# Transformer layer: two feed-forward blocks around top-k attention and spatial gating

A Trainium2 kernel in Tile, and a series of changes to it. Each change is traced through the code, then its result is given.

The kernel runs a gated feed-forward block, a mixer and a second feed-forward block over 1024 tokens, with a layer norm after each. Matrix operands are split into float32r hi and lo parts on the scalar and vector engines (some lo parts on GpSimd), and `mm3` sums three products in PSUM. The mixer scores keys with an indexer, finds the 256th largest score of each row from 256 on bit by bit in the generator `topk`, and feeds the resulting mask as `bias` to the softmax; `pump` interleaves that generator with the gating branch. Large tiles other than `act_hi` and `act_lo` share the `page`, `w`, `raw` and `tmp` tags of one SBUF pool, and PSUM is shared out under the tags `one` and `two`. The framework derives the waits for the tiles' data and slots from tile accesses, so the order in which tiles of a tag are first written and last used decides whether every tile gets a slot.

## The inputs

The reference program's inputs, by name, type and shape:

~~~text
x: float32 [1, 1024, 1024]
ffn1_w1: float32 [1, 1024, 2816]
ffn1_w3: float32 [1, 1024, 2816]
ffn1_w2: float32 [1, 2816, 1024]
ln1_g: float32 [1, 1024]
ln1_b: float32 [1, 1024]
w_in: float32 [1, 1024, 1988]
kv_norm_g: float32 [1, 128]
w_uk: float32 [1, 8, 128, 64]
w_uv: float32 [1, 8, 128, 64]
gmlp_ln_g: float32 [1, 512]
gmlp_ln_b: float32 [1, 512]
gmlp_ws: float32 [1, 8, 128, 128]
gmlp_bs: float32 [1, 8, 128]
w_out: float32 [1, 1024, 1024]
ln2_g: float32 [1, 1024]
ln2_b: float32 [1, 1024]
ffn2_w1: float32 [1, 1024, 2816]
ffn2_w3: float32 [1, 1024, 2816]
ffn2_w2: float32 [1, 2816, 1024]
ln3_g: float32 [1, 1024]
ln3_b: float32 [1, 1024]
~~~

## The kernel

This version passes the check below.

~~~python
from contextlib import ExitStack
import concourse.bass as bass
import concourse.tile as tile
from concourse import mybir
from concourse.masks import make_identity
F32 = mybir.dt.float32
F32R = mybir.dt.float32r
I32 = mybir.dt.int32
BF16 = mybir.dt.bfloat16
AF = mybir.ActivationFunctionType
ALU = mybir.AluOpType
AX = mybir.AxisListType
P = 128
T = 1024
D = 1024
KD = D // P
NT = T // P
HALF = 512
DFF = 2816
NF = DFF // P
NH = 8
EPS = 1e-5
BIG = float(2 ** 100)
ALPHA = float(2 ** 0.25)
N_PAGES = 21
N_W = 12
N_RAW = 3
class Net:
    def __init__(self, ctx, nc, tc, ins, out):
        self.nc, self.tc, self.ins, self.out = nc, tc, ins, out
        pool = lambda name, **kw: ctx.enter_context(tc.tile_pool(name=name, **kw))
        self.const = pool("const", bufs=1)
        self.big = pool("big", bufs=1)
        self.work = pool("work", bufs=1)
        self.psum = pool("psum", bufs=1, space=bass.MemoryType.PSUM)
        self.dram = pool("dram", bufs=1, space=bass.MemoryType.DRAM)
        self.n = 0
        self.ident = self.const.tile([P, P], F32, tag="ident", name="ident")
        make_identity(nc, self.ident)
        self.act_hi = self.big.tile([P, NT, KD, P], F32R, tag="ahi", name="act_hi")
        self.act_lo = self.big.tile([P, NT, KD, P], F32R, tag="alo", name="act_lo")
    def name(self, s):
        self.n += 1
        return f"{s}_{self.n}"
    def page(self, s, shape=(P, 1024), dt=F32):
        return self.work.tile(list(shape), dt, tag="page", bufs=N_PAGES, name=self.name(s))
    def wpage(self, s, shape=(P, 1024)):
        return self.work.tile(list(shape), F32R, tag="w", bufs=N_W, name=self.name(s))
    def raw(self, s, shape=(P, 1024)):
        return self.work.tile(list(shape), F32, tag="raw", bufs=N_RAW, name=self.name(s))
    def tmp(self, s, shape=(P, HALF), dt=F32):
        return self.work.tile(list(shape), dt, tag="tmp", bufs=4, name=self.name(s))
    def small(self, s, w):
        return self.work.tile([P, w], F32, tag=f"s{w}", bufs=16 if w == 1 else 6, name=self.name(s))
    def flags(self, n):
        return self.tmp("flags", (P, 1024), BF16)[:, :n]
    def bank(self, s):
        return self.psum.tile([P, HALF], F32, tag="one", bufs=4, name=self.name(s))
    def banks(self, s):
        return self.psum.tile([P, 2 * HALF], F32, tag="two", bufs=2, name=self.name(s))
    def split(self, src, hi, lo, eng=None):
        nc = self.nc
        nc.scalar.activation(hi, src, AF.Copy)
        (eng or nc.vector).tensor_tensor(lo, src, hi.bitcast(F32), ALU.subtract)
    def load_w(self, src, s, shape=(P, 1024), eng=None):
        raw = self.raw(s, shape)
        self.nc.sync.dma_start(raw, src)
        hi, lo = self.wpage(s + "h", shape), self.wpage(s + "l", shape)
        self.split(raw, hi, lo, eng)
        return hi, lo
    def mm3(self, out, a, b, start, stop):
        mm = self.nc.tensor.matmul
        mm(out, a[0], b[0], start=start, stop=False)
        mm(out, a[0], b[1], start=False, stop=False)
        mm(out, a[1], b[0], start=False, stop=stop)
    def act_cols(self, h, k):
        s = slice(4 * h, 4 * h + 4)
        return self.act_hi[:, s, k, :], self.act_lo[:, s, k, :]
    def act_tile(self, t, k):
        return self.act_hi[:, t, k, :], self.act_lo[:, t, k, :]
    def rsqrt(self, y, v, scale, eps):
        V = self.nc.vector
        w = v.shape[-1]
        h, t, i = (self.small("rs", w) for _ in range(3))
        V.tensor_scalar(t, v, float(scale), float(eps), ALU.mult, ALU.add)
        V.tensor_scalar(h, t, -0.5, None, ALU.mult)
        V.tensor_scalar(i.bitcast(I32), t.bitcast(I32), 1, None, ALU.logical_shift_right)
        V.tensor_scalar(y.bitcast(I32), i.bitcast(I32), -1, 0x5F3759DF, ALU.mult, ALU.add)
        for _ in range(3):
            V.tensor_tensor(t, y, y, ALU.mult)
            V.tensor_tensor(t, t, h, ALU.mult)
            V.scalar_tensor_tensor(y, t, 1.5, y, ALU.add, ALU.mult)
    def layernorm(self, dst, src, g, b, spread=False):
        nc, V = self.nc, self.nc.vector
        n = src.shape[-1]
        c = n // HALF
        st = self.small("st", 6 * c)
        for j in range(c):
            V.bn_stats(st[:, 6 * j : 6 * j + 6], src[:, j * HALF : (j + 1) * HALF])
        mv, rs = self.small("mv", 2), self.small("rstd", 1)
        V.bn_aggr(mv, st)
        self.rsqrt(rs, mv[:, 1:2], 1.0, EPS)
        if spread:
            nm = self.small("nm", 1)
            V.scalar_tensor_tensor(nm, mv[:, 0:1], -1.0, rs, ALU.mult, ALU.mult)
            for j in range(c):
                s = slice(j * HALF, (j + 1) * HALF)
                nc.scalar.activation(dst[:, s], src[:, s], AF.Identity, bias=nm, scale=rs)
                nc.gpsimd.tensor_tensor(dst[:, s], dst[:, s], g[:, s], ALU.mult)
                (V if spread == "add" else nc.gpsimd).tensor_tensor(dst[:, s], dst[:, s], b[:, s], ALU.add)
            return
        V.scalar_tensor_tensor(dst, src, mv[:, 0:1], g, ALU.subtract, ALU.mult)
        V.scalar_tensor_tensor(dst, dst, rs, b, ALU.mult, ALU.add)
    def rows(self, name):
        src = self.ins[name]
        n = src.shape[-1]
        t = self.page(name, (P, n))
        self.nc.sync.dma_start(t, src.partition_broadcast(P))
        return t
    def to_act(self, t, src):
        for q in range(2):
            ps = self.bank("tr")
            for j in range(4):
                k = 4 * q + j
                self.nc.tensor.transpose(ps[:, j * P : (j + 1) * P], src[:, k * P : (k + 1) * P], self.ident)
            ps = ps.rearrange("p (k c) -> p k c", k=4)
            self.split(ps, self.act_hi[:, t, 4 * q : 4 * q + 4, :], self.act_lo[:, t, 4 * q : 4 * q + 4, :])
    def ffn(self, w13, w2, begin, load_acc, norm, after):
        nc = self.nc
        G = 2
        NG = NF // G
        L = NG - 1
        W13, W2, H, acc = {}, {}, {}, []
        def load13(f, j):
            W13[f, j] = self.load_w(w13[f, :, j], "w13", (P, KD, P))
        def load2(g):
            for f in range(g * G, g * G + G):
                W2[f] = self.load_w(w2[f], "w2")
        def p1(f, h):
            ps = self.banks("ab")
            for j in range(2):
                o = ps[:, j * HALF : (j + 1) * HALF]
                for k in range(KD):
                    w = W13[f, j]
                    self.mm3(o, (w[0][:, k], w[1][:, k]), self.act_cols(h, k), k == 0, k == KD - 1)
            s = self.tmp("s")
            nc.scalar.activation(s, ps[:, :HALF], AF.Silu)
            nc.vector.tensor_tensor(s, s, ps[:, HALF:], ALU.mult)
            hh = self.page("h", (P, 2, HALF), F32R)
            self.split(s, hh[:, 0], hh[:, 1])
            H[f, h] = hh
        def p2(groups, t):
            h = t // 4
            fs = [f for g in groups for f in range(g * G, g * G + G)]
            tl = slice((t % 4) * P, (t % 4) * P + P)
            for mh in range(2):
                ms = slice(mh * HALF, (mh + 1) * HALF)
                ps = self.bank("y")
                for f in fs:
                    hh, w = H[f, h], W2[f]
                    self.mm3(ps, (hh[:, 0, tl], hh[:, 1, tl]), (w[0][:, ms], w[1][:, ms]), f == fs[0], f == fs[-1])
                nc.vector.scalar_tensor_tensor(acc[t][:, ms], ps, 0.5, acc[t][:, ms], ALU.mult, ALU.add)
        half = lambda h: range(4 * h, 4 * h + 4)
        load13(0, 0)
        begin(0)
        load13(0, 1)
        load13(1, 0)
        load13(1, 1)
        for g in range(L):
            f0 = g * G
            p1(f0, 0)
            if g == 0:
                begin(1)
            p1(f0 + 1, 0)
            if g == 0:
                acc.extend(load_acc())
            for t in half(1) if g else ():
                p2([g - 1], t)
            load2(g)
            p1(f0, 1)
            p1(f0 + 1, 1)
            for f in range(f0 + G, f0 + 2 * G):
                for j in range(2):
                    load13(f, j)
            for t in half(0) if g < L - 1 else ():
                p2([g], t)
        f0 = L * G
        p1(f0, 0)
        p1(f0, 1)
        load2(L)
        p1(f0 + 1, 0)
        for t in half(0):
            p2([L - 1, L], t)
            norm(t, acc[t])
        p1(f0 + 1, 1)
        for t in half(1):
            p2([L - 1, L], t)
            norm(t, acc[t])
            for u in {4: (0, 1), 5: (2,), 6: (3,)}.get(t, ()):
                after(u, acc[u])
        return [lambda t=t: after(t, acc[t]) for t in half(1)]
    def load_x(self, h):
        for k in range(KD):
            r = self.page("xT", (P, HALF))
            self.nc.sync.dma_start(r, self.ins["xT"][k * P : (k + 1) * P, h * HALF : (h + 1) * HALF])
            s = slice(4 * h, 4 * h + 4)
            self.split(r.rearrange("p (t c) -> p t c", t=4), self.act_hi[:, s, k, :], self.act_lo[:, s, k, :])
    def load_acc(self, src):
        acc = []
        for t in range(NT):
            a = self.page("xacc")
            self.nc.sync.dma_start(a, src[t * P : (t + 1) * P, :])
            self.nc.scalar.activation(a, a, AF.Copy, scale=ALPHA)
            acc.append(a)
        return acc
    def mixer_consts(self):
        nc, ins = self.nc, self.ins
        c = self.const
        self.kvg = c.tile([P, P], F32, tag="kvg", name="kvg")
        nc.sync.dma_start(self.kvg, ins["kv_norm_g"].partition_broadcast(P))
        self.bs = c.tile([P, NH], F32, tag="bs", name="bs")
        nc.sync.dma_start(self.bs, ins["bsT"])
        self.wi = c.tile([P, NT, 4], F32, tag="wi", name="wi")
    def gate_consts(self):
        nc, ins = self.nc, self.ins
        raw = self.raw("ws", (P, NH, P))
        nc.sync.dma_start(raw, ins["wsT"])
        nc.gpsimd.affine_select(
            out=raw, in_=raw, pattern=[[0, NH], [1, P]], compare_op=ALU.is_ge, fill=0.0, base=0, channel_multiplier=-1
        )
        self.ws = self.wpage("wsh", (P, NH, P)), self.wpage("wsl", (P, NH, P))
        self.split(raw, *self.ws)
        self.glg = self.page("glg", (P, 2, HALF))
        nc.sync.dma_start(self.glg[:, 0], ins["gmlp_ln_g"].partition_broadcast(P))
        nc.sync.dma_start(self.glg[:, 1], ins["gmlp_ln_b"].partition_broadcast(P))
    def w_uk(self):
        nc, ins = self.nc, self.ins
        raw = self.raw("wuk", (P, NH, P))
        nc.sync.dma_start(raw, ins["w_ukT"])
        nc.scalar.activation(raw, raw, AF.Copy, scale=0.125)
        self.wuk = self.wpage("wukh", (P, NH, P)), self.wpage("wukl", (P, NH, P))
        self.split(raw, *self.wuk)
    def w_uv(self):
        nc = self.nc
        raw = self.raw("wuv", (P, 4, 2, 64))
        nc.sync.dma_start(raw, self.ins["w_uvT"])
        hi, lo = self.wpage("wuvh", (P, 4, 2, P)), self.wpage("wuvl", (P, 4, 2, P))
        nc.gpsimd.memset(hi.bitcast(F32), 0.0)
        nc.gpsimd.memset(lo.bitcast(F32), 0.0)
        for j in range(2):
            s = slice(64 * j, 64 * j + 64)
            self.split(raw[:, :, j], hi[:, :, j, s], lo[:, :, j, s])
        self.wuv = hi, lo
    def load_t(self, i):
        return self.load_w(self.ins["w_inT"][i], "wT", (P, KD, P), self.nc.gpsimd)
    def proj_t(self, w, t0, n):
        ps = self.bank("pT")[:, : n * P]
        for k in range(KD):
            x = self.act_hi[:, t0 : t0 + n, k, :], self.act_lo[:, t0 : t0 + n, k, :]
            self.mm3(ps, (w[0][:, k], w[1][:, k]), x, k == 0, k == KD - 1)
        return ps
    def piece(self, src):
        w = src.shape[-1]
        ws = [self.load_w(src[j], "wN", (P, 2, w), self.nc.gpsimd) for j in range(4)]
        for t in range(NT):
            ps = self.bank("pN")[:, :w]
            for k in range(KD):
                u = ws[k // 2]
                self.mm3(ps, self.act_tile(t, k), (u[0][:, k % 2], u[1][:, k % 2]), k == 0, k == KD - 1)
            yield t, ps
    def stack(self, dst, ps, lo, s):
        nc = self.nc
        for j in range(2):
            r = slice(64 * j, 64 * j + 64)
            nc.scalar.activation(dst[j][r, s], ps[r], AF.Copy)
            nc.vector.tensor_tensor(lo[r, s], ps[r], dst[j][r, s].bitcast(F32), ALU.subtract)
        for j in range(2):
            nc.gpsimd.dma_start(dst[j][64 - 64 * j : 128 - 64 * j, s], lo[64 * j : 64 * j + 64, s])
    def mm2(self, out, a, b):
        self.nc.tensor.matmul(out, a, b[0], start=True, stop=False)
        self.nc.tensor.matmul(out, a, b[1], start=False, stop=True)
    def indexer_operands(self, tail):
        self.ki = self.page("kih", dt=F32R), self.page("kil", dt=F32R)
        self.qi = [self.page("qi", dt=F32R) for _ in range(4)]
        lo = [self.page("qil", dt=F32R) for _ in range(2)]
        ws = [self.load_t(i) for i in (6, 4, 5)]
        for h in range(2):
            for i, w in enumerate(ws):
                t0 = 4 if h else 2 if i else 0
                n = 4 * h + 4 - t0
                ps = self.proj_t(w, t0, n)
                s = slice(t0 * P, (t0 + n) * P)
                if i:
                    self.stack(self.qi[2 * i - 2 : 2 * i], ps, lo[i - 1], s)
                else:
                    self.split(ps, self.ki[0][:, s], self.ki[1][:, s])
            for f in tail if h == 0 else ():
                f()
    def latent(self, craw):
        nc, V = self.nc, self.nc.vector
        ms, rs = self.small("ms", NT), self.small("crs", NT)
        for t in range(NT):
            st, mv = self.small("st", 6), self.small("mv", 2)
            V.bn_stats(st, craw[:, t])
            V.bn_aggr(mv, st)
            V.scalar_tensor_tensor(ms[:, t : t + 1], mv[:, 0:1], mv[:, 0:1], mv[:, 1:2], ALU.mult, ALU.add)
        self.rsqrt(rs, ms, 1.0, EPS)
        for t in range(NT):
            V.scalar_tensor_tensor(craw[:, t], craw[:, t], rs[:, t : t + 1], self.kvg, ALU.mult, ALU.mult)
        self.c = self.page("ch", (P, NT, P), F32R), self.page("cl", (P, NT, P), F32R)
        self.split(craw, *self.c)
        self.cT = self.page("cTh", dt=F32R), self.page("cTl", dt=F32R)
        for q in range(2):
            ps = self.bank("tr")
            for j in range(4):
                nc.tensor.transpose(ps[:, j * P : (j + 1) * P], craw[:, 4 * q + j], self.ident)
            s = slice(q * HALF, (q + 1) * HALF)
            self.split(ps, self.cT[0][:, s], self.cT[1][:, s])
    @staticmethod
    def chunks(s):
        return (1, max(s, 256)) if s <= HALF else (2, s // 2)
    def scores(self, i):
        nc = self.nc
        s = (i + 1) * P
        n, w = self.chunks(s)
        dst = self.score[i]
        tl = slice(i * P, (i + 1) * P)
        for h in range(4):
            ps = self.banks("lg")
            for j in range(n):
                ks = slice(j * w, (j + 1) * w)
                self.mm2(ps[:, j * HALF : j * HALF + w], self.qi[h][:, tl], (self.ki[0][:, ks], self.ki[1][:, ks]))
            rl = self.page("relu")[:, :s]
            view = ps.rearrange("p (j c) -> p j c", j=2)[:, :n, :w]
            nc.scalar.activation(rl.rearrange("p (j c) -> p j c", j=n), view, AF.Relu)
            wi = self.wi[:, i, h : h + 1]
            if h == 0:
                nc.vector.tensor_scalar(dst, rl, wi, None, ALU.mult)
            else:
                nc.vector.scalar_tensor_tensor(dst, rl, wi, dst, ALU.mult, ALU.add)
        nc.gpsimd.affine_select(
            out=dst[:, i * P :], in_=dst[:, i * P :], pattern=[[-1, P]], compare_op=ALU.is_ge, fill=-3.0e38, base=0, channel_multiplier=1
        )
    def topk(self, blocks, n_act):
        nc, V = self.nc, self.nc.vector
        w = len(blocks)
        tag = f"tk{blocks[0]}"
        val, fa, fb, d, m, thr, fn, need = (self.const.tile([P, w], F32, tag=f"{tag}{n}", name=f"{tag}{n}") for n in range(8))
        di, mi, fni = d.bitcast(I32), m.bitcast(I32), fn.bitcast(I32)
        for j, i in enumerate(blocks):
            nc.gpsimd.memset(thr[:, j : j + 1], float((i + 1) * P - (512 if j < n_act else 256)))
        def below(f, j):
            s = self.score[blocks[j]]
            V.tensor_scalar(self.flags(s.shape[-1]), s, f, None, ALU.is_lt, ALU.add, accum_out=val[:, j : j + 1])
        def count(f):
            for j, i in enumerate(blocks):
                fj = 0.0 if f is None else f[:, j : j + 1]
                if j < n_act:
                    s = self.score[i]
                    out = self.flags(s.shape[-1])
                    nc.scalar.activation(out, s, AF.Sign, bias=fj, scale=-1.0, accum_out=val[:, j : j + 1])
                else:
                    below(fj, j)
            V.tensor_tensor(di, val, thr, ALU.is_gt)
        count(None)
        V.tensor_scalar(mi, di, -1.0, None, ALU.mult)
        V.tensor_scalar(fa.bitcast(I32), mi, 1 << 30, None, ALU.bitwise_xor)
        yield
        for b in range(30, -1, -1):
            V.tensor_scalar(fni, fa.bitcast(I32), (1 << b) >> 1, None, ALU.bitwise_xor)
            count(fa)
            V.scalar_tensor_tensor(fb.bitcast(I32), di, b, fni, ALU.logical_shift_left, ALU.bitwise_xor)
            fa, fb = fb, fa
            yield
        if n_act:
            c = slice(0, n_act)
            fi = fa.bitcast(I32)[:, c]
            V.tensor_scalar(mi[:, c], mi[:, c], 1, None, ALU.bitwise_or)
            V.tensor_tensor(fni[:, c], fi, mi[:, c], ALU.add)
            for j in range(n_act):
                below(fn[:, j : j + 1], j)
            V.tensor_scalar(val[:, c], val[:, c], -256.0, None, ALU.add)
            V.tensor_tensor(di[:, c], val[:, c], thr[:, c], ALU.is_le)
            V.tensor_scalar(di[:, c], di[:, c], -1.0, None, ALU.mult)
            V.tensor_tensor(di[:, c], di[:, c], mi[:, c], ALU.bitwise_and)
            V.tensor_tensor(fi, fi, di[:, c], ALU.add)
            yield
        if 3 in blocks:
            b1, b2 = (self.page("bias", (P, 2048), BF16) for _ in range(2))
            self.bias.update({3: b1[:, :512], 4: b1[:, 512:1152], 5: b1[:, 1152:1920], 6: b2[:, :896], 7: b2[:, 896:1920]})
        for j, i in enumerate(blocks):
            s = self.score[i]
            n = s.shape[-1]
            t = fa[:, j : j + 1]
            V.tensor_scalar(self.flags(n), s, t, 256.0, ALU.is_gt, ALU.subtract, accum_out=need[:, j : j + 1])
            eq = self.flags(n)
            rank = self.page("rank")[:, :n]
            V.tensor_scalar(eq, s, t, None, ALU.is_equal)
            V.tensor_tensor_scan(rank, eq, eq, 0.0, ALU.add, ALU.max)
            V.scalar_tensor_tensor(eq, rank, need[:, j : j + 1], eq, ALU.is_gt, ALU.mult)
            V.scalar_tensor_tensor(eq, s, t, eq, ALU.is_lt, ALU.add)
            V.tensor_scalar(self.bias[i], eq, -BIG, None, ALU.mult)
            yield
    def pump(self, n):
        for _ in range(n):
            for g in list(self.bg):
                try:
                    next(g)
                except StopIteration:
                    self.bg.remove(g)
    def gate_norm(self, h):
        nc = self.nc
        vn = [[self.page("vn", (P, 4, 256), F32R) for _ in range(2)] for _ in range(2)]
        for t in range(4 * h, 4 * h + 4):
            v = self.v[t // 2][:, t % 2]
            self.layernorm(v, v, self.glg[:, 0], self.glg[:, 1])
            for q in range(2):
                self.split(v[:, q * 256 : q * 256 + 256], vn[q][0][:, t % 4], vn[q][1][:, t % 4], nc.gpsimd)
        return vn
    def gate(self, vn):
        nc = self.nc
        for q in range(2):
            sv = self.page("sv", (P, 4, 256))
            for gg in range(4):
                g = 4 * q + gg
                ps = self.bank("sv")[:, :256]
                s = slice(gg * 64, gg * 64 + 64)
                self.mm3(ps, (self.ws[0][:, g], self.ws[1][:, g]), (vn[q][0][:, :, s], vn[q][1][:, :, s]), True, True)
                nc.scalar.activation(
                    sv[:, :, s], ps.rearrange("p (c d) -> p c d", c=4), AF.Identity, bias=self.bs[:, g : g + 1]
                )
            self.sv.append(sv)
    def gated(self, t, ps, u0):
        nc = self.nc
        V = nc.gpsimd
        u = self.tmp("u", (P, 384))
        nc.scalar.activation(u, ps, AF.Gelu_apprx_tanh)
        s0, s1 = self.sv[2 * (t // 4)][:, t % 4], self.sv[2 * (t // 4) + 1][:, t % 4]
        gm = self.tmp("gm")
        V.tensor_tensor(gm[:, 0:128], u0[:, t], s0[:, 0:128], ALU.mult)
        V.tensor_tensor(gm[:, 128:256], u[:, 0:128], s0[:, 128:256], ALU.mult)
        V.tensor_tensor(gm[:, 256:512], u[:, 128:384], s1, ALU.mult)
        return gm
    def to_gmT(self, t, gm):
        nc = self.nc
        if t % 2 == 0:
            self.gmT.append((self.page("gmh", (P, 2, 4, P), F32R), self.page("gml", (P, 2, 4, P), F32R)))
        hi, lo = self.gmT[-1]
        pt = self.bank("tr")
        for j in range(4):
            nc.tensor.transpose(pt[:, j * P : (j + 1) * P], gm[:, j * P : (j + 1) * P], self.ident)
        self.split(pt.rearrange("p (j c) -> p j c", j=4), hi[:, t % 2], lo[:, t % 2])
    def load_wout(self, part):
        return [self.load_w(self.ins["w_out"][part * 4 + k], "wo", eng=self.nc.gpsimd) for k in range(4)]
    def wout(self, wo, lhs, x, scale):
        for mh in range(2):
            ms = slice(mh * HALF, (mh + 1) * HALF)
            ps = self.bank("y")
            for k in range(4):
                self.mm3(ps, lhs(k), (wo[k][0][:, ms], wo[k][1][:, ms]), k == 0, k == 3)
            self.nc.vector.scalar_tensor_tensor(x[:, ms], x[:, ms], scale, ps, ALU.mult, ALU.add)
    def q_abs(self, between):
        q = []
        for j in range(4):
            w = self.load_t(j)
            two = [self.page("q", dt=F32R) for _ in range(2)]
            lo = self.page("ql", dt=F32R)
            for h in range(2):
                self.stack(two, self.proj_t(w, 4 * h, 4), lo, slice(h * HALF, (h + 1) * HALF))
            q.extend(two)
            between()
        self.w_uk()
        for h in range(2):
            for head in range(NH):
                ps = self.bank("qa")
                u = [x[:, head] for x in self.wuk]
                qh = q[head][:, h * HALF : (h + 1) * HALF]
                self.nc.tensor.matmul(ps, u[0], qh, start=True, stop=False)
                self.nc.tensor.matmul(ps, u[1], qh, start=False, stop=True)
                s = slice(4 * h, 4 * h + 4)
                self.split(ps.rearrange("p (t c) -> p t c", t=4), self.act_hi[:, s, head, :], self.act_lo[:, s, head, :])
    def softmax(self, i, head):
        nc, V = self.nc, self.nc.vector
        s = (i + 1) * P
        n, w = self.chunks(s)
        ps = self.banks("sc")
        for j in range(n):
            ks = slice(j * w, (j + 1) * w)
            self.mm3(ps[:, j * HALF : j * HALF + w], self.act_tile(i, head), (self.cT[0][:, ks], self.cT[1][:, ks]), True, True)
        if head % 4 < 2:
            p = self.page("p")
        else:
            p = self.work.tile([P, 1024], F32, tag="w", bufs=N_W, name=self.name("p"))
        m, l = self.small("m", 1), self.small("l", 1)
        view = ps.rearrange("p (j c) -> p j c", j=2)[:, :n, :w]
        pv = p[:, : n * w].rearrange("p (j c) -> p j c", j=n)
        bv = self.bias[i].rearrange("p (j c) -> p j c", j=n)
        V.tensor_tensor_reduce(pv, view, bv, 1.0, -3.0e38, ALU.add, ALU.max, m)
        V.tensor_scalar(m, m, -1.0, None, ALU.mult)
        p = p[:, :s]
        nc.scalar.activation(p, p, AF.Exp, bias=m, accum_out=l)
        V.reciprocal(l, l)
        nc.gpsimd.tensor_scalar(p, p, l, 0.0, ALU.mult, ALU.add)
        return p
    def attend(self, i, hg, ps4, olat):
        nc = self.nc
        o = self.bank("ol")
        for j in range(i + 1):
            pt = self.bank("tr")
            for hh in range(4):
                nc.tensor.transpose(pt[:, hh * P : (hh + 1) * P], ps4[hh][:, j * P : (j + 1) * P], self.ident)
            pT = self.page("pT", (P, 2, HALF), F32R)
            self.split(pt, pT[:, 0], pT[:, 1])
            self.mm3(o, (self.c[0][:, j], self.c[1][:, j]), (pT[:, 0], pT[:, 1]), j == 0, j == i)
        o = o.rearrange("p (h c) -> p h c", h=4)
        self.split(o, olat[0][:, :, i % 2], olat[1][:, :, i % 2])
    def attention(self, wo, x1, norm, after):
        nc = self.nc
        ready, olat, attT, later = {}, {}, {}, []
        def values(job):
            pair, hg, b = job
            if b == 0:
                olat[pair, hg] = [self.page("ol", (P, 4, 2, P), F32R) for _ in range(2)]
            self.attend(2 * pair + b, hg, ready.pop(job), olat[pair, hg])
        def heads(pair, hg):
            if hg == 0:
                attT[pair] = [self.page("at", (P, 4, 2, P), F32R) for _ in range(2)]
            at = attT[pair]
            for jj in range(2):
                ps = self.bank("at")[:, :256]
                for e in range(2):
                    w = [x[:, 2 * hg + jj, e] for x in self.wuv]
                    o = [x[:, 2 * jj + e] for x in olat[pair, hg]]
                    self.mm3(ps, w, o, e == 0, e == 1)
                ps = ps.rearrange("p (b c) -> p b c", b=2)
                self.split(ps, at[0][:, 2 * hg + jj], at[1][:, 2 * hg + jj])
        def outputs(pair):
            for b in range(2):
                t = 2 * pair + b
                x = self.raw("xr")
                nc.sync.dma_start(x, x1[t * P : (t + 1) * P, :])
                at = attT[pair]
                self.wout(wo, lambda k: (at[0][:, k, b], at[1][:, k, b]), x, 1.0)
                norm(t, x)
                later.append([2, lambda t=t, x=x: after(t, x)])
        prev = None
        for job in [(pair, hg, b) for pair in range(4) for hg in range(2) for b in range(2)]:
            pair, hg, b = job
            ready[job] = [self.softmax(2 * pair + b, 4 * hg + hh) for hh in range(4)]
            for l in later:
                l[0] -= 1
            while later and later[0][0] <= 0:
                later.pop(0)[1]()
            if prev:
                values(prev)
                if prev[2]:
                    heads(*prev[:2])
                if prev[1:] == (1, 1):
                    outputs(prev[0])
            prev = job
        values(prev)
        heads(*prev[:2])
        outputs(prev[0])
        return [f for _, f in later]
    def mixer(self, x1, tail, norm, after):
        nc, ins = self.nc, self.ins
        self.mixer_consts()
        self.indexer_operands(tail)
        self.v = [self.page("v", (P, 2, HALF)) for _ in range(4)]
        craw = self.page("c", (P, NT, P))
        for t, ps in self.piece(ins["w_inA"]):
            nc.scalar.activation(craw[:, t], ps[:, 0:128], AF.Copy)
            nc.scalar.activation(self.wi[:, t], ps[:, 128:132], AF.Copy, scale=0.0625)
            nc.scalar.activation(self.v[t // 2][:, t % 2, 0:252], ps[:, 132:384], AF.Gelu_apprx_tanh)
        pg = [self.page("score") for _ in range(5)]
        self.score = {7: pg[0], 6: pg[1][:, :896], 5: pg[2][:, :768], 4: pg[3][:, :640], 2: pg[3][:, 640:], 3: pg[4][:, :512]}
        b0 = self.const.tile([P, 896], BF16, tag="bias", name="bias")
        self.bias = {0: b0[:, :256], 1: b0[:, 256:512], 2: b0[:, 512:]}
        for i in range(2):
            nc.gpsimd.memset(self.bias[i], 0.0)
            nc.gpsimd.affine_select(
                out=self.bias[i], in_=self.bias[i], pattern=[[-1, 256]], compare_op=ALU.is_ge, fill=-BIG, base=i * P, channel_multiplier=1
            )
        for i in (2, 3, 4, 5, 6, 7):
            self.scores(i)
        self.bg = [self.topk([7, 5, 4, 6, 3, 2], 3)]
        u0 = self.page("u0", (P, NT, P))
        self.gate_consts()
        self.sv, self.gmT = [], []
        for t, ps in self.piece(ins["w_inB"]):
            nc.scalar.activation(self.v[t // 2][:, t % 2, 252:512], ps[:, 0:260], AF.Gelu_apprx_tanh)
            nc.scalar.activation(u0[:, t], ps[:, 260:388], AF.Gelu_apprx_tanh)
            if t == 3:
                vn = self.gate_norm(0)
            if t < 3:
                self.pump(1)
        self.gate(vn)
        gm = []
        for t, ps in self.piece(ins["w_inC"]):
            if t == 0:
                vn = self.gate_norm(1)
            gm.append(self.gated(t, ps, u0))
            if t:
                self.to_gmT(t - 1, gm[t - 1])
            if t == 3:
                self.gate(vn)
            if t > 3:
                self.pump(2)
        self.to_gmT(7, gm[7])
        wo = self.load_wout(1)
        for t in range(NT):
            x = self.page("xr")
            nc.sync.dma_start(x, x1[t * P : (t + 1) * P, :])
            hi, lo = self.gmT[t // 2]
            self.wout(wo, lambda k: (hi[:, t % 2, k], lo[:, t % 2, k]), x, ALPHA)
            nc.sync.dma_start(x1[t * P : (t + 1) * P, :], x)
            self.pump(2)
        self.q_abs(lambda: self.pump(2))
        self.pump(1000)
        self.latent(craw)
        self.w_uv()
        wo = self.load_wout(0)
        return self.attention(wo, x1, norm, after)
    def run(self):
        nc, ins = self.nc, self.ins
        x1 = self.dram.tile([T, D], F32, tag="x1", name="x1_spill")
        x2 = self.dram.tile([T, D], F32, tag="x2", name="x2_spill")
        gb = {}
        def normed(n, dst, spread):
            def norm(t, x):
                if n not in gb:
                    gb[n] = self.rows(f"ln{n}_g"), self.rows(f"ln{n}_b")
                self.layernorm(x, x, *gb[n], spread if n < 3 or t < 7 else False)
                nc.sync.dma_start(dst[t * P : (t + 1) * P, :], x)
            return norm
        tail = self.ffn(ins["ffn1_w13"], ins["ffn1_w2"], self.load_x, lambda: self.load_acc(ins["x"]), normed(1, x1, "add"), self.to_act)
        tail = self.mixer(x1, tail, normed(2, x2, True), self.to_act)
        def begin(h):
            for f in tail if h else ():
                f()
        self.ffn(ins["ffn2_w13"], ins["ffn2_w2"], begin, lambda: self.load_acc(x2), normed(3, self.out[0], "add"), lambda t, x: None)
def layouts(i):
    import numpy as np
    c = np.ascontiguousarray
    a = {}
    x = i["x"][0]
    a["x"], a["xT"] = c(x), c(x.T)
    for f in ("ffn1", "ffn2"):
        w = np.stack([i[f + "_w1"][0], i[f + "_w3"][0]])
        a[f + "_w13"] = c(w.reshape(2, KD, P, NF, P).transpose(3, 2, 0, 1, 4))
        a[f + "_w2"] = c(i[f + "_w2"][0].reshape(NF, P, D))
    for n in ("ln1", "ln2", "ln3"):
        a[n + "_g"], a[n + "_b"] = c(i[n + "_g"][0]), c(i[n + "_b"][0])
    w = i["w_in"][0]
    cols = lambda lo, n: w[:, lo : lo + n]
    q, lat, qi, ki, wi, u, v = (cols(o, n) for o, n in ((0, 512), (512, 128), (640, 256), (896, 64), (960, 4), (964, 512), (1476, 512)))
    wt = np.concatenate([q, qi, ki, ki], 1)
    a["w_inT"] = c(wt.reshape(KD, P, 7, P).transpose(2, 1, 0, 3))
    for n, p in (("A", [lat, wi, v[:, :252]]), ("B", [v[:, 252:], u[:, :128]]), ("C", [u[:, 128:]])):
        a["w_in" + n] = c(np.concatenate(p, 1).reshape(4, 2, P, -1).transpose(0, 2, 1, 3))
    a["kv_norm_g"] = c(i["kv_norm_g"][0])
    a["gmlp_ln_g"], a["gmlp_ln_b"] = c(i["gmlp_ln_g"][0]), c(i["gmlp_ln_b"][0])
    a["bsT"] = c(i["gmlp_bs"][0].T)
    a["wsT"] = c(i["gmlp_ws"][0].transpose(2, 0, 1))
    uk = i["w_uk"][0].transpose(2, 0, 1)
    a["w_ukT"] = c(np.concatenate([uk, uk], 0))
    a["w_uvT"] = c(i["w_uv"][0].transpose(1, 0, 2).reshape(P, 4, 2, 64))
    a["w_out"] = c(i["w_out"][0].reshape(KD, P, D))
    return a
def program(nc, shapes):
    ins = {n: nc.dram_tensor(f"in_{n}_dram", s, F32, kind="ExternalInput").ap() for n, s in shapes.items()}
    out = nc.dram_tensor("out_0_dram", (1, T, D), F32, kind="ExternalOutput").ap()
    with tile.TileContext(nc) as tc, ExitStack() as ctx:
        Net(ctx, nc, tc, ins, out).run()
def kernel(**inputs):
    import numpy as np
    import concourse.bacc as bacc
    from concourse.bass_utils import run_bass_kernel_spmd
    arrays = layouts({n: np.asarray(v) for n, v in inputs.items()})
    nc = bacc.Bacc("TRN2", target_bir_lowering=False, num_devices=1, dynamic_dma_scratch_size=2048)
    program(nc, {n: v.shape for n, v in arrays.items()})
    r = run_bass_kernel_spmd(nc, [{f"in_{n}_dram": v for n, v in arrays.items()}], core_ids=[0])
    return r.results[0]["out_0_dram"]
~~~

## The check

Each version is built for the chip and then run in the instruction-level simulator with its race detector on. The run must end, and the outputs must be finite and agree with the reference within bounds. A version can fail by a data race (a PSUM bank conflict among them), a semaphore race, a deadlock, NaN or inf, wrong values, a read of memory that it has not written, or a refusal by the build. The simulator fills memory that was never written with NaN and refuses most reads of bytes that still belong to an earlier tile. Tile gives a tile its slot at its first write; tiles of one tag take their slots in the order in which the code first writes them, while other ready work may be reordered; a deadlock over slots is found when the kernel is built.

## Change 1, to the kernel above

~~~diff
--- before.py
+++ after.py
@@ -22,7 +22,7 @@
 EPS = 1e-5
 BIG = float(2 ** 100)
 ALPHA = float(2 ** 0.25)
-N_PAGES = 21
+N_PAGES = 20
 N_W = 12
 N_RAW = 3
 class Net:
@@ -53,7 +53,7 @@
     def small(self, s, w):
         return self.work.tile([P, w], F32, tag=f"s{w}", bufs=16 if w == 1 else 6, name=self.name(s))
     def flags(self, n):
-        return self.tmp("flags", (P, 1024), BF16)[:, :n]
+        return self.work.tile([P, 1024], BF16, tag="flags", bufs=1, name=self.name("flags"))[:, :n]
     def bank(self, s):
         return self.psum.tile([P, HALF], F32, tag="one", bufs=4, name=self.name(s))
     def banks(self, s):
@@ -413,7 +413,7 @@
         vn = [[self.page("vn", (P, 4, 256), F32R) for _ in range(2)] for _ in range(2)]
         for t in range(4 * h, 4 * h + 4):
             v = self.v[t // 2][:, t % 2]
-            self.layernorm(v, v, self.glg[:, 0], self.glg[:, 1])
+            self.layernorm(v, v, self.glg[:, 0], self.glg[:, 1], True)
             for q in range(2):
                 self.split(v[:, q * 256 : q * 256 + 256], vn[q][0][:, t % 4], vn[q][1][:, t % 4], nc.gpsimd)
         return vn
@@ -583,7 +583,7 @@
             )
         for i in (2, 3, 4, 5, 6, 7):
             self.scores(i)
-        self.bg = [self.topk([7, 5, 4, 6, 3, 2], 3)]
+        self.bg = [self.topk([2, 3], 1), self.topk([6, 5, 7, 4], 2)]
         u0 = self.page("u0", (P, NT, P))
         self.gate_consts()
         self.sv, self.gmT = [], []
@@ -592,8 +592,7 @@
             nc.scalar.activation(u0[:, t], ps[:, 260:388], AF.Gelu_apprx_tanh)
             if t == 3:
                 vn = self.gate_norm(0)
-            if t < 3:
-                self.pump(1)
+            self.pump(1)
         self.gate(vn)
         gm = []
         for t, ps in self.piece(ins["w_inC"]):
@@ -604,8 +603,7 @@
                 self.to_gmT(t - 1, gm[t - 1])
             if t == 3:
                 self.gate(vn)
-            if t > 3:
-                self.pump(2)
+            self.pump(2)
         self.to_gmT(7, gm[7])
         wo = self.load_wout(1)
         for t in range(NT):
@@ -677,7 +675,7 @@
     import concourse.bacc as bacc
     from concourse.bass_utils import run_bass_kernel_spmd
     arrays = layouts({n: np.asarray(v) for n, v in inputs.items()})
-    nc = bacc.Bacc("TRN2", target_bir_lowering=False, num_devices=1, dynamic_dma_scratch_size=2048)
+    nc = bacc.Bacc("TRN2", target_bir_lowering=False, num_devices=1, dynamic_dma_scratch_size=1024)
     program(nc, {n: v.shape for n, v in arrays.items()})
     r = run_bass_kernel_spmd(nc, [{f"in_{n}_dram": v for n, v in arrays.items()}], core_ids=[0])
     return r.results[0]["out_0_dram"]
~~~

The change splits `topk` into two generators, moves `pump` calls earlier, gives `flags` its own one-slot tag, sets `N_PAGES` to 20, halves the DMA scratch and runs `gate_norm` through the `spread` path. Two things are to be checked: whether `self.bias` holds every block's entry before either generator reads it, and whether 20 `page` slots cover the tiles live when the `bias` and `rank` pages are written.

In `topk`, `self.bias.update(...)` for entries 3 to 7 stands under `if 3 in blocks:`, so only `topk([2, 3], 1)` makes them; entries 0 to 2 are views of `b0`, set before. Both generators have `n_act` above 0, so each yields once after `count(None)`, 31 times in the bit loop and once under `if n_act:`. Call 34 is the first to use `self.bias`. `pump` walks `list(self.bg)` in order, so in round 34 the update comes before the second generator takes `self.bias[6]`.

Pieces B and C give 8 and 16 rounds, so round 34 falls in the `wout` loop at `t` 4. Live then are `craw`, 5 score pages, 4 `gmT` pages, one `xr`, 2 `bias` and 2 `rank`: 15 of 20. The second `gate` call asks for more: at most `craw`, 5 score, `u0`, 4 `gmT`, 4 `vn`, 4 `sv`, or 19.

Each `eq` begins and ends between two yields, so one `flags` slot serves. The `spread` path forms `x * rs - mean * rs`, then applies `g` and `b`, the same norm.

Verdict: it passes the check.

Result: the version passed the check.

## Change 2, on top of change 1

~~~diff
--- before.py
+++ after.py
@@ -22,7 +22,7 @@
 EPS = 1e-5
 BIG = float(2 ** 100)
 ALPHA = float(2 ** 0.25)
-N_PAGES = 20
+N_PAGES = 21
 N_W = 12
 N_RAW = 3
 class Net:
@@ -53,7 +53,7 @@
     def small(self, s, w):
         return self.work.tile([P, w], F32, tag=f"s{w}", bufs=16 if w == 1 else 6, name=self.name(s))
     def flags(self, n):
-        return self.work.tile([P, 1024], BF16, tag="flags", bufs=1, name=self.name("flags"))[:, :n]
+        return self.tmp("flags", (P, 1024), BF16)[:, :n]
     def bank(self, s):
         return self.psum.tile([P, HALF], F32, tag="one", bufs=4, name=self.name(s))
     def banks(self, s):
@@ -460,23 +460,22 @@
                 self.mm3(ps, lhs(k), (wo[k][0][:, ms], wo[k][1][:, ms]), k == 0, k == 3)
             self.nc.vector.scalar_tensor_tensor(x[:, ms], x[:, ms], scale, ps, ALU.mult, ALU.add)
     def q_abs(self, between):
-        q = []
+        qT = {}
         for j in range(4):
             w = self.load_t(j)
-            two = [self.page("q", dt=F32R) for _ in range(2)]
-            lo = self.page("ql", dt=F32R)
             for h in range(2):
-                self.stack(two, self.proj_t(w, 4 * h, 4), lo, slice(h * HALF, (h + 1) * HALF))
-            q.extend(two)
+                ps = self.proj_t(w, 4 * h, 4)
+                q = self.page("qT", (P, 2, HALF), F32R)
+                self.split(ps, q[:, 0], q[:, 1])
+                qT[j, h] = q
             between()
         self.w_uk()
         for h in range(2):
             for head in range(NH):
+                r = slice(64 * (head % 2), 64 * (head % 2) + 64)
+                j = head // 2
                 ps = self.bank("qa")
-                u = [x[:, head] for x in self.wuk]
-                qh = q[head][:, h * HALF : (h + 1) * HALF]
-                self.nc.tensor.matmul(ps, u[0], qh, start=True, stop=False)
-                self.nc.tensor.matmul(ps, u[1], qh, start=False, stop=True)
+                self.mm3(ps, (self.wuk[0][r, j], self.wuk[1][r, j]), (qT[j, h][r, 0], qT[j, h][r, 1]), True, True)
                 s = slice(4 * h, 4 * h + 4)
                 self.split(ps.rearrange("p (t c) -> p t c", t=4), self.act_hi[:, s, head, :], self.act_lo[:, s, head, :])
     def softmax(self, i, head):
@@ -675,7 +674,7 @@
     import concourse.bacc as bacc
     from concourse.bass_utils import run_bass_kernel_spmd
     arrays = layouts({n: np.asarray(v) for n, v in inputs.items()})
-    nc = bacc.Bacc("TRN2", target_bir_lowering=False, num_devices=1, dynamic_dma_scratch_size=1024)
+    nc = bacc.Bacc("TRN2", target_bir_lowering=False, num_devices=1, dynamic_dma_scratch_size=2048)
     program(nc, {n: v.shape for n, v in arrays.items()})
     r = run_bass_kernel_spmd(nc, [{f"in_{n}_dram": v for n, v in arrays.items()}], core_ids=[0])
     return r.results[0]["out_0_dram"]
~~~

The change keeps `q_abs` projections as hi/lo pages `qT[j, h]`, multiplies 64-row slices of them with `mm3`, and returns `flags` to `tmp`, `N_PAGES` to 21 and the DMA scratch to 2048. Two things are to be checked: whether the eight `qT` pages find slots beside the live `score`, `bias` and `rank` pages, and whether `self.wuk[0][r, j]` and `self.wuk[1][r, j]` hold the weights of `head`.

`pump` runs 8 rounds in piece B, 16 in piece C and 16 in the `wout` loop, 40 before `q_abs`. The generators yield 35 and 37 times, so both are exhausted in round 38, and no score or `rank` page is used after it. `craw` and 2 `bias` pages stay; eight `qT` pages make 11 of 21. That place holds.

`w_ukT` is `np.concatenate([uk, uk], 0)`, loaded as `(P, NH, P)`: partitions 0-63 and 64-127 hold the same 64 rows, and the middle index is the head. Slice `r` therefore only picks one of two equal copies. The new code indexes the middle axis with `j = head // 2`, which runs 0, 0, 1, 1, 2, 2, 3, 3 over the eight heads. The other operand is right: block `j` of `w_inT` carries heads `2j` and `2j + 1`, and `qT[j, h][r, 0]` is `head`.

So only head 0 meets its own weights. Heads 1 to 7 use another head's, and indices 4 to 7 are never read. `softmax` reads these products through `act_tile(i, head)`, so seven heads get finite but wrong logits and the output is wrong.

Verdict: it gives wrong values.

Result: the version gave wrong values.

~~~text
output 0 (1, 1024, 1024): relative error 2.614e-01 (under 2e-2 is asked for); farthest at (0, 245, 221): -0.013215065002441406 for -49.98371124267578
~~~

## Change 3, on top of change 1

~~~diff
--- before.py
+++ after.py
@@ -22,7 +22,7 @@
 EPS = 1e-5
 BIG = float(2 ** 100)
 ALPHA = float(2 ** 0.25)
-N_PAGES = 20
+N_PAGES = 21
 N_W = 12
 N_RAW = 3
 class Net:
@@ -53,7 +53,7 @@
     def small(self, s, w):
         return self.work.tile([P, w], F32, tag=f"s{w}", bufs=16 if w == 1 else 6, name=self.name(s))
     def flags(self, n):
-        return self.work.tile([P, 1024], BF16, tag="flags", bufs=1, name=self.name("flags"))[:, :n]
+        return self.tmp("flags", (P, 1024), BF16)[:, :n]
     def bank(self, s):
         return self.psum.tile([P, HALF], F32, tag="one", bufs=4, name=self.name(s))
     def banks(self, s):
@@ -675,7 +675,7 @@
     import concourse.bacc as bacc
     from concourse.bass_utils import run_bass_kernel_spmd
     arrays = layouts({n: np.asarray(v) for n, v in inputs.items()})
-    nc = bacc.Bacc("TRN2", target_bir_lowering=False, num_devices=1, dynamic_dma_scratch_size=1024)
+    nc = bacc.Bacc("TRN2", target_bir_lowering=False, num_devices=1, dynamic_dma_scratch_size=2048)
     program(nc, {n: v.shape for n, v in arrays.items()})
     r = run_bass_kernel_spmd(nc, [{f"in_{n}_dram": v for n, v in arrays.items()}], core_ids=[0])
     return r.results[0]["out_0_dram"]
~~~

The change sets `N_PAGES` to 21, draws `flags` from the four-slot `tmp` tag again and sets the DMA scratch to 2048, keeping the two `topk` generators. Two things are to be checked: whether `tmp` always yields a slot for `flags` while `u`, `gm[t - 1]` and `gm[t]` are held, and whether the SBUF tiles, both sets of `tk` tiles included, fit beside the scratch.

In piece C, step `t` writes `u`, then `gm[t]`, then `to_gmT(t - 1, gm[t - 1])` reads the older tile, and only then does `pump(2)` write `flags`. Besides `flags`, at most `u`, `gm[t - 1]` and `gm[t]` hold `tmp` slots, three of four. In `count` each `flags` tile has one instruction, which reads finished scores and a threshold, so its slot returns without any later `tmp` tile. In the next step `gm[t]`, the new `u` and the new `gm` need three slots before `to_gmT(t, ...)` frees `gm[t]`. When `eq` is written, in the `wout` loop, no `u` or `gm` tile has a reader left.

For SBUF, 36 slots of `page`, `w` and `raw` at 4 KiB make 144 KiB, four `tmp` slots 8 and the padded small tags 1.4375. `act_hi` and `act_lo` take 64. The constants, with sixteen `tk` tiles of 32 padded bytes, take 3.40625, and the scratch 2. The sum is 222.84 KiB; the Trainium skill (SBUF — State Buffer) gives a partition 224 KiB.

Verdict: it passes the check.

Result: the version passed the check.

## Change 4, to the kernel above

~~~diff
--- before.py
+++ after.py
@@ -62,10 +62,13 @@
         nc = self.nc
         nc.scalar.activation(hi, src, AF.Copy)
         (eng or nc.vector).tensor_tensor(lo, src, hi.bitcast(F32), ALU.subtract)
-    def load_w(self, src, s, shape=(P, 1024), eng=None):
+    def load_w(self, src, s, shape=(P, 1024), eng=None, page=None):
         raw = self.raw(s, shape)
         self.nc.sync.dma_start(raw, src)
-        hi, lo = self.wpage(s + "h", shape), self.wpage(s + "l", shape)
+        if page:
+            hi, lo = self.page(s + "h", shape, F32R), self.page(s + "l", shape, F32R)
+        else:
+            hi, lo = self.wpage(s + "h", shape), self.wpage(s + "l", shape)
         self.split(raw, hi, lo, eng)
         return hi, lo
     def mm3(self, out, a, b, start, stop):
@@ -135,7 +138,7 @@
             W13[f, j] = self.load_w(w13[f, :, j], "w13", (P, KD, P))
         def load2(g):
             for f in range(g * G, g * G + G):
-                W2[f] = self.load_w(w2[f], "w2")
+                W2[f] = self.load_w(w2[f], "w2", page=g == L)
         def p1(f, h):
             ps = self.banks("ab")
             for j in range(2):
~~~

The change lets `load_w` place its hi and lo tiles under the `page` tag and uses that for `W2` of the last `ffn` group. Two things are to be checked: whether `acc`, the live `H` tiles, the four `W2` pages and the `gb` rows fit in `N_PAGES` slots at the first `norm`, and whether the first-write order of `page` tiles lets `p1(f0 + 1, 1)` get its slot.

`NF` is 22 and `G` is 2, so `L` is 10, and only `load2(L)` has `page=g == L` true: hi and lo for `f` 20 and 21, four pages. Pass `g` 9 skips `p2([g], t)` for the first half, so `H[18, 0]`, `H[19, 0]`, `H[18, 1]` and `H[19, 1]` stay. `p1` adds `H[20, 0]`, `H[20, 1]` and `H[21, 0]`. At the first `norm` there are 8 `acc`, 7 `H`, 4 `W2` and 2 `gb` pages: 21, exactly `N_PAGES`.

From the 8 `acc` and 4 `H` pages already placed, the first-write order is `H[20, 0]`, `H[20, 1]`, four `W2`, `H[21, 0]`, two `gb`, then `H[21, 1]`. The first nine fill the 21 slots, and the last must wait for a release.

The four `H[f, 0]` pages are read for the last time by `p2([L - 1, L], t)` with `t` 0 to 3. Those calls use `acc`, `H[f, 0]`, `W2` and a PSUM bank, all obtainable without `H[21, 1]`, and they stand before `p1(f0 + 1, 1)`. They free four slots, and `H[21, 1]` takes one.

Verdict: it passes the check.

Result: the version passed the check.

## Change 5, to the kernel above

~~~diff
--- before.py
+++ after.py
@@ -22,7 +22,7 @@
 EPS = 1e-5
 BIG = float(2 ** 100)
 ALPHA = float(2 ** 0.25)
-N_PAGES = 21
+N_PAGES = 20
 N_W = 12
 N_RAW = 3
 class Net:
@@ -53,7 +53,7 @@
     def small(self, s, w):
         return self.work.tile([P, w], F32, tag=f"s{w}", bufs=16 if w == 1 else 6, name=self.name(s))
     def flags(self, n):
-        return self.tmp("flags", (P, 1024), BF16)[:, :n]
+        return self.work.tile([P, 1024], BF16, tag="flags", bufs=1, name=self.name("flags"))[:, :n]
     def bank(self, s):
         return self.psum.tile([P, HALF], F32, tag="one", bufs=4, name=self.name(s))
     def banks(self, s):
~~~

The change lowers `N_PAGES` from 21 to 20 and moves `flags` from the shared `tmp` tag to a `flags` tag with one slot. Two things are to be checked: whether 20 slots cover the `page` tiles that must be live together in `ffn`, `mixer` and `attention`, and whether each `flags` tile in `topk`, `eq` included, is finished with before the next one needs the slot.

At the end of `ffn` there are 8 `acc`, at most 8 `H` and 2 `gb` pages: 18. In `mixer` the second `gate` call needs at most `craw`, 5 score pages, `u0`, 4 `gmT`, 4 `vn` and 4 `sv`: 19. `topk` reaches its `bias` pages in call 34; 27 rounds precede `q_abs`, so that falls at `j` 3, beside `craw`, 5 score, 8 `q` and one `ql`. With 2 `bias` and one `rank` that is 18. In `attention`, `values` sees 2 `bias`, 2 `c`, 2 `cT`, 4 `p`, 2 `ol`, 2 `at`, 2 `gb` and one `pT`: 17. All stay within 20.

In `count` and `below` a `flags` tile is the output of one instruction and is never read; only `accum_out` is used. In the block loop the tile for `need` is also written once, before `eq`. `eq` is last read by `V.tensor_scalar(self.bias[i], eq, -BIG, None, ALU.mult)`, which stands before the `yield` and before any further `flags` tile. The slot of the `rank` page written in between waits on no later `flags` tile, so no circle forms. SBUF use falls by 4 KiB and rises by 2.

Verdict: it passes the check.

Result: the version passed the check.
